# A change to a kernel

A Trainium2 kernel in raw Bass. Each change is traced through the code before it is run; then its result is given, and at the end why.

## The inputs

From the reference program:

~~~python
D_MODEL = 2048
BATCH = 1
SEQ = 512
DEPTH = 1
MIX_W = D_MODEL
ATT_W = MIX_W // 2
HEAD_DIM = 128
N_ATT_HEADS = ATT_W // HEAD_DIM
CONV_W = MIX_W // 4
CONV_TAPS = 3
POOL_W = MIX_W - ATT_W - CONV_W
POOL_WINDOWS = (2, 4, 8, 16)
POOL_GROUP = POOL_W // len(POOL_WINDOWS)
Q_BLOCK = 128
LN_EPS = 1e-5
DEEPNORM_ALPHA = (2 * DEPTH) ** 0.25
DEEPNORM_BETA = (8 * DEPTH) ** -0.25
IN_WIDTHS = (ATT_W, ATT_W, ATT_W, ATT_W, N_ATT_HEADS,
             CONV_W, CONV_W, CONV_W, CONV_W, POOL_W, POOL_W)
IN_W = sum(IN_WIDTHS)
IN_SPLITS = tuple(sum(IN_WIDTHS[:i + 1]) for i in range(len(IN_WIDTHS) - 1))
CHUNK = 64
D_MIX = D_MODEL
ATTN_WIDTH = D_MIX // 2
SSD_WIDTH = D_MIX - ATTN_WIDTH
ATTN_HEAD_DIM = 128
ATTN_Q_HEADS = ATTN_WIDTH // ATTN_HEAD_DIM
ATTN_KV_HEADS = 2
ROPE_THETA = 500000.0
ROPE_PARTIAL_DIV = 4
IDX_HEADS = 16
IDX_HEAD_DIM = 64
IDX_TOPK_MAX = 256
SSD_HEAD_DIM = 64
SSD_HEADS = SSD_WIDTH // SSD_HEAD_DIM
SSD_GROUPS = 4
SSD_STATE = 128
SSD_CONV = 4
def setup_inputs(seed=0):
    out = dict(first_inputs(seed))
    for name, value in second_inputs(seed + 1).items():
        if name != "x":
            out[name + "_2"] = value
    return out
def setup_inputs(seed=0):
    import zlib
    import numpy as np
    out = dict(_drawn_inputs(seed))
    spreads = {}
    factors = {'pool_scale': 4.027, 'conv_b_2': 8.0, 'd_skip_2': 2.692, 'ln_b_2': 5.569}
    for name, (base, spread) in spreads.items():
        noise = np.random.default_rng([zlib.crc32(name.encode()), seed]).standard_normal(out[name].shape)
        drawn = base * np.exp(spread * noise) if base else spread * noise
        out[name] = __import__('jax').numpy.asarray(drawn.astype(out[name].dtype))
    for name, factor in factors.items():
        out[name] = (out[name] * factor).astype(out[name].dtype)
    return out
~~~

## The kernel

This version passes the check below. Parts that the changes do not touch are left out, as marked.

~~~python
from contextlib import ExitStack, contextmanager
import concourse.bass as bass
from concourse import mybir
import numpy as np
P = 128
S = 512
D = 2048
QB = S // P
KT = D // P
UNIT = 1024
UK = UNIT // P
HEADS = 8
# ... lines 13 to 23 left out
T_CONV = T_HEAD1 + 4 * HEADS
T_POOL = T_CONV + 4 * 4
T_BACK1 = T_POOL + 2 * 4
T_MISC = T_BACK1 + 16
T_SSD = T_MISC + 1
T_IDX = T_SSD + 6 * GROUPS
T_KV = T_IDX + 8
T_HEAD2 = T_KV + 4
T_BACK2 = T_HEAD2 + 2 * HEADS
# ... lines 33 to 45 stand in the diff
    def __init__(self, eng, sem):
        self.eng, self.sem, self.n, self.off = eng, sem, 0, 0
    def __call__(self, ins):
        ins.then_inc(self.sem, 1)
        self.n += 1
        self.eng.wait_ge(self.sem, self.off + self.n)
# ... lines 52 to 62 left out
def tile_at(first, n, i=0, per=0):
    return (first + n) // 2 + i * (per // 2), (first + n) % 2
BACK_ORDER = [list(range(12)) + [15, 14, 13, 12], list(range(8, 16)) + list(range(8))]
def block_kernel(nc, x_t, x_rows, w_fg, stream, params, pool_w, ln1, ln2, rope_idx, rope_qk, out):
    fp32, fp32r = mybir.dt.float32, mybir.dt.float32r
    ACT, ALU, AX = mybir.ActivationFunctionType, mybir.AluOpType, mybir.AxisListType.X
    MULT, ADD, SUB, MIN, MAX = ALU.mult, ALU.add, ALU.subtract, ALU.min, ALU.max
    h_rows = nc.dram_tensor("h_rows", [S, D], fp32, kind="Internal").ap()
    with ExitStack() as ctx:
        def sb(name, shape, dt=fp32):
            return ctx.enter_context(nc.sbuf_tensor(name, shape, dt))
        def sem(name):
            return ctx.enter_context(nc.semaphore(name))
        planes_hi = sb("planes_hi", [P, KT, S], fp32r)
        planes_lo = sb("planes_lo", [P, KT, S], fp32r)
        feats = sb("feats", [P, KT, S])
        raw = sb("raw", [P, 4, UNIT])
        w_hi = sb("w_hi", [P, 4, UNIT], fp32r)
        w_lo = sb("w_lo", [P, 4, UNIT], fp32r)
        kT = sb("kT", [P, 2, S])
        vN = sb("vN", [P, 2, QB, P])
        qT = sb("qT", [P, S])
        vT = sb("vT", [P, S])
# ... lines 86 to 89 left out
        bias = sb("bias", [P, QB, S])
# ... lines 91 to 93 left out
        rope_q = sb("rope_q", [P, 2, S])
# ... lines 95 to 98 left out
        par = sb("par", [P, NPAR])
# ... lines 100 to 105 left out
        chunk_decay = sb("chunk_decay", [P, QB, 16])
# ... lines 107 to 111 left out
        rstd = sb("rstd", [P, QB, 2])
        top8 = sb("top8", [P, QB, 8])
        ea = sb("ea", [SSD_HEADS, 1])
        sqrt_table = sb("sqrt_table", [P, 1])
        causal = rope_q[:, 1, :]
        cum_row = rope_q[0:SSD_HEADS, 0, :]
# ... lines 118 to 123 stand in the diff
        fg_raw = vN[:, 0, 0, :].rearrange("p (k c) -> p k c", k=KT)
# ... lines 125 to 130 stand in the diff
        Z = [[probsT[:, 0, :], probsT[:, 1, :]], [feats[:, 4, :], feats[:, 5, :]]]
        LB = [tmp[:, :], probsT[:, 2, :]]
        EB = [probsT[:, 3, :], qT[:, :]]
        QI = [probs[:, 0, :], probs[:, 1, :], probs[:, 2, :], probs[:, 3, :], probsT[:, 0, :], probsT[:, 1, :],
              feats[:, 0, :], feats[:, 1, :]]
        RELU = [[tmp, qT, vT], [gT, probsT[:, 2, :], probsT[:, 3, :]]]
        banks = [ctx.enter_context(nc.psum_tensor(f"bank{i}", [P, S], fp32)) for i in range(8)]
# ... lines 138 to 143 stand in the diff
        acc_taken = sem("acc_taken")
        x_loaded = [sem(f"x_loaded{c}") for c in range(len(X_CUTS))]
        fg_loaded, fg_zeroed = sem("fg_loaded"), sem("fg_zeroed")
        first_hi, first_ready = sem("first_hi"), sem("first_ready")
        par_loaded, poolw_loaded = sem("par_loaded"), sem("poolw_loaded")
        rope_i_loaded, rope_q_loaded = sem("rope_i_loaded"), sem("rope_q_loaded")
        consts, waits_passed = sem("consts"), sem("waits_passed")
        plane_hi, planes_ready = sem("plane_hi"), sem("planes_ready")
        act_steps, dve_steps, pool_steps = sem("act_steps"), sem("dve_steps"), sem("pool_steps")
        fg_turn = sem("fg_turn")
        cum_ready, cum_turned = sem("cum_ready"), sem("cum_turned")
        cum_row_ready, cum_spread = sem("cum_row_ready"), sem("cum_spread")
        scores_done, logits_ready = sem("scores_done"), sem("logits_ready")
        probs_ready, probs_scaled = sem("probs_ready"), sem("probs_scaled")
        probs_turned, probsT_ready, pv_done = sem("probs_turned"), sem("probsT_ready"), sem("pv_done")
        gate_exp, feat_done = sem("gate_exp"), sem("feat_done")
        v_turned, v_ready = sem("v_turned"), sem("v_ready")
        pool_in, pool_done = sem("pool_in"), sem("pool_done")
        resid_loaded = [sem("resid_loaded0"), sem("resid_loaded1")]
        ln_loaded, rows_taken = sem("ln_loaded"), sem("rows_taken")
        var_ready, root_ready, rstd_ready = sem("var_ready"), sem("root_ready"), sem("rstd_ready")
# ... lines 165 to 170 stand in the diff
        relu_done = sem("relu_done")
        keys_found, keys_taken = sem("keys_found"), sem("keys_taken")
        k_roped, q_roped = sem("k_roped"), sem("q_roped")
        conv_done, silu_exp, silu_done = sem("conv_done"), sem("silu_exp"), sem("silu_done")
        ssd_mm, ssd_vec, ssd_exp = sem("ssd_mm"), sem("ssd_vec"), sem("ssd_exp")
# ... lines 176 to 178 left out
        def _(sp):
# ... lines 180 to 182 left out
            def load_x(c):
                k0, k1 = X_CUTS[c]
                sp.dma_start(feats[:, k0:k1, :], x_t[:, k0:k1, :]).then_inc(x_loaded[c], 16)
            sp.dma_start(fg_raw, w_fg).then_inc(fg_loaded, 16)
# ... lines 187 to 195 left out
            sp.wait_ge(first_ready, 2)
            load(1, 2)
            sp.wait_ge(first_ready, 3)
            load(1, 3)
            with sp.Fori(2, ROUNDS) as m:
# ... lines 201 to 207 stand in the diff
            def select(ap, op, fill, base, pattern, mult):
                step(nc.gpsimd.affine_select(out=ap, in_=ap, compare_op=op, fill=fill, base=base,
                                             pattern=pattern, channel_multiplier=mult))
            nc.gpsimd.memset(w_hi[:, 0:2, :].bitcast(fp32), 0.0).then_inc(fg_zeroed, 1)
# ... lines 212 to 221 left out
            def low_part(m, s):
                pool.wait_ge(hi_ready, 4 * m + s - 3)
                nc.gpsimd.tensor_sub(w_lo[:, s, :], raw[:, s, :], w_hi[:, s, :].bitcast(fp32)).then_inc(lo_ready, 1)
            def low_parts(start, end):
# ... lines 226 to 247 stand in the diff
                return nc.tensor.matmul(o, a, b, start=start, stop=stop)
            def turn(o, a):
                k = a.shape[0]
                return nc.tensor.transpose(o, a, ident[0:k, 0:k])
            def project_first():
                pe.wait_ge(first_ready, 2)
                for e in range(KT):
# ... lines 255 to 257 left out
                    pe.wait_ge(planes_ready, e + 1)
                    hi, lo = w_hi[:, 2 + u, P * k:P * k + P], w_lo[:, 2 + u, P * k:P * k + P]
                    mm(M[:, :], fg_w[:, e, :], planes_hi[:, e, :], e == 0, False)
                    fg_last = mm(M[:, :], fg_w[:, e, :], planes_lo[:, e, :], False, e == KT - 1)
                    if k == UK - 1:
                        fg_last.then_inc(unit_used, 1)
                    mm(ACC[1][:, :], hi, planes_hi[:, e, :], e == 0, False)
                    mm(ACC[1][:, :], hi, planes_lo[:, e, :], False, False)
                    last = mm(ACC[1][:, :], lo, planes_hi[:, e, :], False, e == KT - 1)
                last.then_inc(unit_used, 2)
            def project(tile, acc_before, planes_cut=None, between=None):
                m, p = tile
                if acc_before is not None:
                    pe.wait_ge(acc_taken, acc_before)
                for u in range(2):
                    s = 2 * p + u
                    pe.wait_ge(lo_ready, 4 * m + s - 3)
                    for k in range(UK):
                        e = u * UK + k
                        if planes_cut is not None:
                            pe.wait_ge(planes_ready, planes_cut(e))
                        hi, lo = w_hi[:, s, P * k:P * k + P], w_lo[:, s, P * k:P * k + P]
                        mm(ACC[p][:, :], hi, planes_hi[:, e, :], e == 0, False)
                        mm(ACC[p][:, :], hi, planes_lo[:, e, :], False, False)
                        last = mm(ACC[p][:, :], lo, planes_hi[:, e, :], False, e == KT - 1)
# ... lines 283 to 288 stand in the diff
                    mm(B[i][:, 0:n], qT[:, P * i:n], kT[:, g, 0:n]).then_inc(scores_done, 1)
            def head_turn(a):
                for i in range(QB):
                    pe.wait_ge(probs_scaled, 4 * a + i + 1)
                    for j in range(i + 1):
                        last = turn(B[j][:, P * i:P * i + P], probs[:, i, P * j:P * j + P])
                last.then_inc(probs_turned, 1)
            def head_pv(a, g, dst=O):
                pe.wait_ge(probsT_ready, a + 1)
                for j in range(QB):
                    last = mm(dst[:, P * j:S], vN[:, g, j, :], probsT[:, j, P * j:S], j == 0, j == QB - 1)
                last.then_inc(pv_done, 1)
            def turn_v(dst, src):
                for j in range(QB):
                    last = turn(dst[:, P * j:P * j + P], src[:, P * j:P * j + P])
                last.then_inc(v_turned, 1)
            def turn_and_spread(h):
                pe.wait_ge(acc_taken, T_HEAD1 + 4 * h + 3)
# ... lines 307 to 310 left out
                mm(O[:, :], ones[0:HEADS, :], cum_row[0:HEADS, :]).then_inc(cum_spread, 1)
            def attn_start1(a):
                pe.wait_ge(acc_taken, T_HEAD1 + 4 * a + 2)
# ... lines 314 to 349 left out
            def pool_window(g):
                pe.wait_ge(pool_in, 4 - g)
                mm(O[:, :], poolw[:, g, :], tmp[:, :]).then_inc(pool_done, 1)
# ... lines 353 to 363 left out
            def project_back(blk, first, after_unit, after_row_block):
                for db in range(4):
                    if db >= 2:
                        pe.wait_ge(rows_taken, 16 * blk + 4 * (db - 1))
                    for q in range(4 if db < 3 else 2):
                        m, p = tile_at(first, 4 * db + q)
                        for u in range(2):
                            s = 2 * p + u
                            pe.wait_ge(lo_ready, 4 * m + s - 3)
                            for k in range(2):
                                n = 4 * q + 2 * u + k
                                if db == 0:
                                    pe.wait_ge(planes_ready, (16 if blk == 0 else 48) + n + 1)
                                for r in range(QB):
                                    last = back_products(blk, db, n, s, k, r)
                            last.then_inc(unit_used, 1)
                            if db == 0 and 2 * q + u in after_unit:
                                after_unit[2 * q + u]()
                for r in range(QB):
                    for v in range(4):
                        m, p = tile_at(first, 14 + v // 2)
                        s = 2 * p + v % 2
                        if r == 0:
                            pe.wait_ge(lo_ready, 4 * m + s - 3)
                        for k in range(2):
                            last = back_products(blk, 3, 8 + 2 * v + k, s, k, r)
                        if r == QB - 1:
                            last.then_inc(unit_used, 1)
                        elif v == 3:
                            last.then_inc(rows_summed, 1)
# ... lines 394 to 416 stand in the diff
                for k, src in enumerate(srcs):
                    for i in range(QB):
# ... lines 419 to 424 stand in the diff
                pe.wait_ge(idx_roped, t + 1)
                for i in range(1, QB):
# ... lines 427 to 429 left out
                    for half in range(2):
# ... lines 431 to 433 left out
                        mm(SCORES[half][i - 1][:, 0:n], QI[t][lanes, P * i:n], k_idx[lanes, 0:n]).then_inc(idx_scored, 1)
            def ssd_tile(n):
                project(tile_at(T_SSD, n), T_SSD + n - SK - 1)
            def ssd_turn(g):
                xbc = XBC[g % 2]
                pe.wait_ge(silu_done, 6 * g + 4)
                for c in range(QB):
                    chunk = slice(P * c, P * c + P)
                    last = mm(B[0][:, chunk], xbc[:, 0, chunk], xbc[:, 1, chunk])
                last.then_inc(ssd_mm, 1)
                for src, dst in ((0, B[3]), (2, O), (3, M)):
# ... lines 445 to 449 left out
                    last.then_inc(ssd_mm, 1)
            def ssd_states(g):
                pe.wait_ge(ssd_vec, VEC_STEPS * g + 3)
                for c in range(QB - 1):
                    dst = (B[3] if c < 2 else O)[:, 256 * (c % 2):256 * (c % 2) + 256]
                    last = mm(dst, vT[:, P * c:P * c + P], states[:, c, :])
                last.then_inc(ssd_mm, 1)
            def ssd_spread(g, r):
                pe.wait_ge(ssd_vec, VEC_STEPS * g + (4, 6, 10, 13)[r])
                mm([M, O][r % 2][:, :], ones[0:SSD_HEADS, :], gT[0:SSD_HEADS, :]).then_inc(ssd_mm, 1)
            def ssd_head(g, r):
# ... lines 461 to 463 left out
                for c in range(QB):
                    chunk = slice(P * c, P * c + P)
                    last = mm(dst[lanes, chunk], xdt[:, c, 64 * r:64 * r + 64], L[:, chunk], True, c == 0)
                    if c:
                        last = mm(dst[lanes, chunk], states[:, c, 64 * r:64 * r + 64], E[:, chunk], False, True)
                last.then_inc(ssd_mm, 1)
            def ssd_squares(g):
                pe.wait_ge(ssd_vec, VEC_STEPS * g + 17)
                mm(M[:, :], ones[:, :], LB[0], True, False)
# ... lines 473 to 479 stand in the diff
                    ssd_turn(g)
                ssd_tile(6 * it + 1)
                if g < 0:
                    prepare()
                else:
# ... lines 485 to 491 stand in the diff
                    ssd_head(g, 0)
                    ssd_spread(g, 2)
                ssd_tile(6 * it + 4)
# ... lines 495 to 511 left out
            pe.wait_ge(acc_taken, T_KV + 4 - SK)
# ... lines 513 to 534 left out
        def _(act):
            step = Steps(act, act_steps)
            def signal(ins, s, value):
                ins.then_inc(s, 1)
                act.wait_ge(s, value)
# ... lines 540 to 546 left out
            def turn_round(tile, end=False):
                m, p = tile
                if not end:
                    for u in range(2):
                        round_unit(m + 1, 2 * p + u)
# ... lines 552 to 557 left out
            def head_exps(a):
                for i in range(QB):
                    n = P * (i + 1)
                    act.wait_ge(logits_ready, 4 * a + i + 1)
                    signal(nc.scalar.activation(probs[:, i, 0:n], probs[:, i, 0:n], ACT.Exp, bias=nmax[:, i:i + 1],
                                                scale=-1.0, accum_out=rowsum[:, i:i + 1]),
                           probs_ready, 4 * a + i + 1)
# ... lines 565 to 623 left out
            for n in range(4):
                for k, dst in enumerate((gT[:, :], padded[:, 16:16 + S])):
                    t = tile_at(T_POOL, 2 * n + k)
                    if 2 * n + k < 7:
                        turn_round(t)
                    if k == 0:
                        act.wait_ge(feat_done, HEADS + 4 + n)
# ... lines 631 to 637 stand in the diff
                    if n == KT - 1:
                        turn_round(tile_at(first, 0))
                        turn_round(tile_at(first, 1))
                        act.wait_ge(feat_done, 16 * (blk + 1))
                    cut_hi(BACK_ORDER[blk][n], 16 + 32 * blk + n + 1)
                    if n in after_cut:
                        after_cut[n]()
                def load_resid(db):
                    act.dma_start(resid[db % 2][:, :, :],
# ... lines 647 to 657 stand in the diff
                        load_resid(db + 1)
                    for q in ((2, 3), range(4), range(4), (0, 1))[db]:
                        t = tile_at(first, 4 * db + q)
                        turn_round(t, end=t[0] + 1 >= ROUNDS)
                step(nc.scalar.activation(sqrt_table[:, :], ones[:, 0:1], ACT.Sqrt))
                def root(r):
# ... lines 664 to 703 stand in the diff
            turn_round(tile_at(T_MISC, 0))
            take(tile_at(T_MISC, 0), gT[:, :], T_MISC - SK + 1)
            R = [probs[0:SSD_HEADS, k, :] for k in range(4)]
# ... lines 707 to 713 left out
            def ssd_tile(it, k):
                n = 6 * it + k
                t = tile_at(T_SSD, n)
                turn_round(t)
                if k == 0 and it >= 2:
                    ssd_root(it - 2)
                if it == GROUPS:
                    if k == 0:
                        act.wait_ge(feat_done, 16 + 2 * (it - 1))
                    take(t, QI[k], T_SSD - SK + n + 1)
                    return
                if k < 4:
                    if 4 * it + k:
                        act.wait_ge(conv_done, 4 * it + k)
                    take(t, padded[:, 16:16 + S], T_SSD - SK + n + 1)
                    act.wait_ge(conv_done, 4 * it + k + 1)
                    src = XBC[it % 2][:, k, :]
                else:
                    if it >= 2:
# ... lines 733 to 739 stand in the diff
                signal(nc.scalar.activation(gate[:, :], src, ACT.Exp, scale=-1.0), silu_exp, n + 1)
            def ssd_exps(g, r):
# ... lines 742 to 750 left out
            def relu_scores(t):
                for i in range(1, QB):
                    for half in range(2):
# ... lines 754 to 758 left out
                        signal(nc.scalar.activation(RELU[half][i - 1][:, 0:w], SCORES[half][i - 1][:, 0:w], ACT.Relu),
                               relu_done, n)
            for it in range(GROUPS + 1):
# ... lines 762 to 768 stand in the diff
            t = tile_at(T_IDX, 6)
            turn_round(t)
# ... lines 771 to 794 left out
            with step.loop(1, HEADS, 0) as h:
# ... lines 796 to 799 left out
                take(t, tmp[:, :], T_HEAD2 - SK + 2 * h + 1)
                t = tile_at(T_HEAD2, 1, h, 2)
                turn_round(t)
# ... lines 803 to 809 stand in the diff
            step = Steps(dve, dve_steps)
            def signal(ins, s, value):
                ins.then_inc(s, 1)
                dve.wait_ge(s, value)
# ... lines 814 to 817 left out
            def col(name, i=0):
                return par[:, at(PC[name] + i)]
# ... lines 820 to 822 left out
            def cut_lo(k, value):
                dve.wait_ge(plane_hi, value)
# ... lines 825 to 932 left out
            for n, g in enumerate((3, 2, 1, 0)):
# ... lines 934 to 937 left out
                dve.wait_ge(acc_taken, T_POOL + 2 * n + 2)
# ... lines 939 to 945 left out
                step(V.tensor_mul(tmp[:, 0:w - 1], src[:, 16:16 + w - 1], par[:, PC["inv_count"]:PC["inv_count"] + w - 1]))
# ... lines 947 to 953 left out
            def back_and_norm(blk, first):
                def take_rows(db, r):
                    signal(stt(feats[:, 4 * r + db, :], resid[db % 2][:, r, :], ALPHA, BACK_SETS[blk][db % 2][r][:, :],
                               MULT, ADD), rows_taken, 16 * blk + 4 * db + r + 1)
                    step(V.bn_stats(stats[:, r, db, :], feats[:, 4 * r + db, :]))
                def scales(r):
                    n = 4 * blk + r + 1
                    dve.wait_ge(root_ready, n)
                    step(V.reciprocal(rstd[:, r, 0:1], rstd[:, r, 0:1]))
                    signal(V.tensor_scalar(rstd[:, r, 1:2], mv[:, r, 0:1], rstd[:, r, 0:1], -1.0, MULT, MULT),
# ... lines 964 to 1004 stand in the diff
                waited()
                step(V.stream_shuffle(scratch[0:lanes, :], src[0:lanes, :], mask))
                step(V.tensor_mul(scratch[0:lanes, :], scratch[0:lanes, :], table[0:lanes, 1, :]))
                step(V.tensor_mul(dst[0:lanes, :], src[0:lanes, :], table[0:lanes, 0, :]))
                ins = V.tensor_add(dst[0:lanes, :], dst[0:lanes, :], scratch[0:lanes, :])
# ... lines 1010 to 1015 left out
            R = [probs[0:SSD_HEADS, k, :] for k in range(4)]
            dve.wait_ge(acc_taken, T_MISC - SK + 1)
            step(V.tensor_copy(R[0], gT[64:80, :]))
            step(V.tensor_scalar(R[0], R[0], par[0:SSD_HEADS, PC["dt_bias"]:PC["dt_bias"] + 1], None, ADD))
# ... lines 1020 to 1030 left out
            for c in range(QB):
                chunk, end = slice(P * c, P * c + P), P * c + P - 1
                ins = V.tensor_scalar(R[1][:, chunk], cumT[:, chunk], -1.0, cumT[:, end:end + 1], MULT, ADD)
# ... lines 1034 to 1040 left out
            for k, dst in enumerate((cumN, dtN, wN, ecumN, widxN)):
                ins = V.tensor_copy(dst[:, :, :], M[:, 64 * k:64 * k + 64].rearrange("p (c h) -> p c h", c=QB))
                if k < 4:
# ... lines 1044 to 1051 stand in the diff
                if it == GROUPS:
                    rope(QI[k], QI[k], P, rope_i, swap8, idx_roped, k + 1, padded[:, 16:16 + S])
                    return
                if k < 4:
# ... lines 1056 to 1058 left out
                    for c in (2, 1, 0):
                        ins = stt(dst, padded[:, 13 + c:13 + c + S], col("conv_w2", 4 * ch + c), dst, MULT, ADD)
# ... lines 1061 to 1095 left out
            def operands(g, r, value):
                dve.wait_ge(ssd_exp, EXP_STEPS * g + 2 * r + 2)
                L, E = LB[r % 2], EB[r % 2]
# ... lines 1099 to 1112 left out
            def ssd_gated(g):
                dve.wait_ge(ssd_mm, MM_STEPS * g + 13)
                for t in range(2):
# ... lines 1116 to 1118 left out
                    ins = V.tensor_mul(sq, z, z)
# ... lines 1120 to 1128 left out
            for it in range(GROUPS + 1):
# ... lines 1130 to 1134 left out
                if it >= 2:
                    ssd_normed(it - 2)
                if it >= 1:
# ... lines 1138 to 1144 stand in the diff
                    dve.wait_ge(ssd_mm, MM_STEPS * g + 6)
                    pick_row(g, 1, 6)
                    segments(g, 0, 7)
# ... lines 1148 to 1153 left out
                if it == 1:
                    dve.wait_ge(rope_i_loaded, 16)
# ... lines 1156 to 1161 stand in the diff
                    segments(g, 2, 12)
                    operands(g, 1, 13)
                silu_tile(6 * it + 3)
# ... lines 1165 to 1173 left out
            def sum_scores(t):
                for i in range(1, QB):
                    for half in range(2):
# ... lines 1177 to 1180 left out
                        if t == 0 and half == 0:
                            ins = V.tensor_scalar(bias[:, i, 0:w], relu, wi, None, MULT)
                        else:
                            ins = stt(bias[:, i, 0:w], relu, wi, bias[:, i, 0:w], MULT, ADD)
                        signal(ins, idx_summed, n)
            def rope_q_idx(t):
                dve.wait_ge(acc_taken, T_IDX - SK + t + 1)
# ... lines 1188 to 1241 left out
    half = rot // 2
# ... lines 1243 to 1261 left out
def kernel(**inputs):
# ... lines 1263 to 1288 left out
    par = np.zeros((P, NPAR), np.float32)
    def put(name, x):
        par[:x.shape[0], PC[name]:PC[name] + x.shape[1]] = x
    put("b_f", a["b_f"][0][:, None])
    put("conv_w", a["conv_w"][0].reshape(3, 4, P).transpose(2, 1, 0).reshape(P, 12))
    put("pool_scale", a["pool_scale"][0].reshape(4, P).T)
    put("conv_w2", np.stack([a["conv_w_2"][0][:, c:c + P] for c in xbc_tiles]).transpose(2, 0, 1).reshape(P, 64))
    put("conv_b2", np.stack([a["conv_b_2"][0][c:c + P] for c in xbc_tiles]).T)
    put("dt_bias", a["dt_bias_2"][0][:, None])
# ... lines 1298 to 1303 stand in the diff
        "x_t": np.ascontiguousarray(x.T.reshape(KT, P, S).transpose(1, 0, 2)),
        "x_rows": x,
        "w_fg": np.ascontiguousarray(w1[:, 4096:4104].reshape(KT, P, 8).transpose(1, 0, 2)),
# ... lines 1307 to 1321 left out
~~~

## The check

Each version is built for the chip and then run in the instruction-level simulator with its race detector on. The run must end, and the outputs must be finite and agree with the reference within bounds. A version can fail by a data race, a semaphore race, a deadlock, NaN or inf, wrong values, a read of memory that it has not written, or a refusal by the build. The simulator fills memory that was never written with NaN and refuses most reads of bytes that still belong to an earlier tile.

## Change 1, to the kernel above

~~~diff
--- before.py
+++ after.py
@@ -33,13 +33,14 @@
 T_END = T_BACK2 + 16
 ROUNDS = T_END // 2
 NORM_CUTS = [(0, 1024, 1536, D)] * (QB - 1) + [(0, 640, 1344, D)]
-STORES = 16 * 3
+HALF = D // 2
+STORED = [16 * QB, 16 * QB + 16 * 3 * QB]
 BACK_TILES = 16
 X_CUTS = [(0, 2), (2, 4), (4, 8), (8, 12), (12, KT)]
 PC = {}
 NPAR = 0
 for _name, _n in (("b_f", 1), ("conv_w", 12), ("pool_scale", 4), ("conv_w2", 64), ("conv_b2", 16),
-                  ("dt_bias", 1), ("a_log", 1), ("d_skip", 8), ("norm_w", 8), ("inv_count", 16)):
+                  ("dt_bias", 1), ("a_log", 1), ("d_skip", 8), ("norm_w", 8), ("inv_count", 16), ("ln1_g", KT), ("ln1_b", KT)):
     PC[_name] = NPAR
     NPAR += _n
 class Steps:
@@ -118,6 +119,8 @@
         poolw = probsT[:, 0, :].rearrange("p (g d) -> p g d", g=4)
         gamma = probsT[:, :, :].rearrange("p a b -> p (a b)")
         beta = wide[:, :]
+        gamma1 = [kT[:, 0, :], kT[:, 1, :], rope_q[:, 0, :], rope_q[:, 1, :]]
+        beta1 = [vN[:, 0, :, :].rearrange("p j n -> p (j n)"), vN[:, 1, :, :].rearrange("p j n -> p (j n)"), qT, vT]
         xdt = wide[:, 0:1024].rearrange("p (c f) -> p c f", c=QB)
         states = wide[:, 1024:2048].rearrange("p (c f) -> p c f", c=QB)
         resid = [bias, probs]
@@ -125,6 +128,10 @@
         fg_w = w_hi[:, 0:2, :].rearrange("p s (k c) -> p (s k) c", c=P)
         def norm_part(r, i):
             return feats[:, 4 * r:4 * r + 4, :].rearrange("p a b -> p (a b)")[:, NORM_CUTS[r][i]:NORM_CUTS[r][i + 1]]
+        def row(r):
+            return feats[:, 4 * r:4 * r + 4, :].rearrange("p a b -> p (a b)")
+        def half_row(r, i):
+            return row(r)[:, HALF * i:HALF * i + HALF]
         rope_i = feats[:, 6:8, :]
         k_idx = vN[:, 1, :, :].rearrange("p j n -> p (j n)")
         XBC = [probs, feats]
@@ -138,6 +145,7 @@
         ACC, B, O, M = banks[0:2], banks[2:6], banks[6], banks[7]
         SETS = [B, [ACC[1], ACC[0], O, M]]
         BACK_SETS = [SETS, SETS[::-1]]
+        TURNED = [B, B, [O, M, B[0], B[1]], [B[2], B[3], O, M]]
         SCORES = [[B[1], B[2], B[3]], [B[0], O, M]]
         raw_loaded = [sem(f"raw_loaded{s}") for s in range(4)]
         hi_ready, lo_ready, unit_used = sem("hi_ready"), sem("lo_ready"), sem("unit_used")
@@ -165,6 +173,8 @@
         rows_scaled, rows_normed = sem("rows_scaled"), sem("rows_normed")
         rest_normed, rows_summed = sem("rest_normed"), sem("rows_summed")
         rows_turned, rows_stored = sem("rows_turned"), sem("rows_stored")
+        rest_scaled, act_scaled, bank_scaled = sem("rest_scaled"), sem("act_scaled"), sem("bank_scaled")
+        ln1_loaded = [sem(f"ln1_loaded{db}") for db in range(4)]
         prep_turn, prep_turned = sem("prep_turn"), sem("prep_turned")
         prep_ready, decay_spread = sem("prep_ready"), sem("decay_spread")
         idx_roped, idx_scored, idx_summed = sem("idx_roped"), sem("idx_scored"), sem("idx_summed")
@@ -201,7 +211,7 @@
                 for s in range(4):
                     sp.wait_ge(lo_ready, 4 * m + s - 7)
                     load(m, s)
-            sp.wait_ge(rows_stored, 2 * STORES * QB)
+            sp.wait_ge(rows_stored, STORED[1])
         @block.gpsimd
         def _(pool):
             step = Steps(pool, pool_steps)
@@ -226,22 +236,15 @@
                 with pool.Fori(start, end) as m:
                     for s in range(4):
                         low_part(m, s)
-            def norm_rows(blk):
-                pool.wait_ge(ln_loaded, 32 * (blk + 1))
+            def norm_rows2():
+                pool.wait_ge(ln_loaded, 32)
                 for r in range(QB):
-                    n, part = 4 * blk + r + 1, norm_part(r, 0)
-                    pool.wait_ge(rows_scaled, n)
+                    part = norm_part(r, 0)
+                    pool.wait_ge(rows_scaled, QB + r + 1)
                     step(nc.gpsimd.tensor_mul(part, part, gamma[:, 0:NORM_CUTS[r][1]]))
                     nc.gpsimd.tensor_add(part, part, beta[:, 0:NORM_CUTS[r][1]]).then_inc(rows_normed, 1)
-            m = T_MISC // 2
-            low_parts(1, m)
-            low_part(m, 0)
-            low_part(m, 1)
-            norm_rows(0)
-            low_part(m, 2)
-            low_part(m, 3)
-            low_parts(m + 1, ROUNDS)
-            norm_rows(1)
+            low_parts(1, ROUNDS)
+            norm_rows2()
         @block.tensor
         def _(pe):
             def mm(o, a, b, start=True, stop=True):
@@ -283,6 +286,25 @@
                     last.then_inc(unit_used, 1)
                     if u == 0 and between is not None:
                         between()
+            def project_half(tile, half, acc_before=None):
+                m, p = tile
+                if acc_before is not None:
+                    pe.wait_ge(acc_taken, acc_before)
+                tokens = slice(256 * half, 256 * half + 256)
+                for u in range(2):
+                    s = 2 * p + u
+                    if half == 0:
+                        pe.wait_ge(lo_ready, 4 * m + s - 3)
+                    for k in range(UK):
+                        e = u * UK + k
+                        if e % 4 == 0:
+                            pe.wait_ge(planes_ready, 32 + 4 * (2 * half + 1) + e // 4 + 1)
+                        hi, lo = w_hi[:, s, P * k:P * k + P], w_lo[:, s, P * k:P * k + P]
+                        mm(ACC[p][:, tokens], hi, planes_hi[:, e, tokens], e == 0, False)
+                        mm(ACC[p][:, tokens], hi, planes_lo[:, e, tokens], False, False)
+                        last = mm(ACC[p][:, tokens], lo, planes_hi[:, e, tokens], False, e == KT - 1)
+                    if half == 1:
+                        last.then_inc(unit_used, 1)
             def head_scores(g):
                 for i in range(QB):
                     n = P * (i + 1)
@@ -394,23 +416,32 @@
                         if (r, v) in after_row_block:
                             after_row_block[r, v]()
             def turn_rows(r):
-                pe.wait_ge(rows_normed, r + 1)
-                pe.wait_ge(rest_normed, 2 * r + 2)
+                pe.wait_ge(rows_scaled, r + 1)
+                pe.wait_ge(rest_scaled, r + 1)
                 if r == 0:
                     pe.wait_ge(rows_taken, 12)
-                if r == 1:
+                if r == 2:
                     pe.wait_ge(rows_taken, 16)
-                if r >= 2:
-                    pe.wait_ge(planes_ready, 32 + 4 * (r - 1))
                 for b in range(4):
+                    if r == 1:
+                        pe.wait_ge(planes_ready, 32 + b + 1)
+                    if r == 2 and b >= 2:
+                        pe.wait_ge(planes_ready, 32 + 4 + b - 1)
+                    if r == 3:
+                        pe.wait_ge(planes_ready, 32 + 4 + b + 3)
                     for k in range(4):
-                        last = turn(SETS[r % 2][b][:, P * k:P * k + P], feats[:, 4 * r + b, P * k:P * k + P])
+                        last = turn(TURNED[r][b][:, P * k:P * k + P], feats[:, 4 * r + b, P * k:P * k + P])
                     last.then_inc(rows_turned, 1)
-            project_back(0, T_BACK1, {0: lambda: pool_window(0)}, {(3, 0): lambda: turn_rows(0)})
-            for r in range(1, QB):
-                turn_rows(r)
+            project_back(0, T_BACK1, {0: lambda: pool_window(0)},
+                         {(2, 0): lambda: turn_rows(0), (3, 2): lambda: turn_rows(1)})
             SK = BACK_TILES
-            project(tile_at(T_MISC, 0), T_MISC - SK - 1, lambda e: 32 + 4 * (QB - 1) + e // 4 + 1)
+            pe.wait_ge(rows_taken, 14)
+            project_half(tile_at(T_MISC, 0), 0, T_MISC - SK - 1)
+            turn_rows(2)
+            project_half(tile_at(T_SSD, 0), 0)
+            turn_rows(3)
+            project_half(tile_at(T_MISC, 0), 1)
+            project_half(tile_at(T_SSD, 0), 1)
             def prepare():
                 pe.wait_ge(prep_turn, 5)
                 srcs = [cumT[:, :]] + [probs[0:SSD_HEADS, k, :] for k in range(4)]
@@ -419,6 +450,7 @@
                         c = 64 * k + 16 * i
                         last = turn(M[:, c:c + 16], src[:, P * i:P * i + P])
                 last.then_inc(prep_turned, 1)
+            def spread_decay():
                 pe.wait_ge(prep_ready, 1)
                 mm(O[:, 0:64], last_row[:, :], ecumN[:, :, :].rearrange("p c h -> p (c h)")).then_inc(decay_spread, 1)
             def idx_scores(t):
@@ -473,7 +505,8 @@
                 mm(M[:, :], ones[:, :], LB[1], False, True).then_inc(ssd_mm, 1)
             for it in range(GROUPS + 1):
                 g = it - 1
-                ssd_tile(6 * it)
+                if it:
+                    ssd_tile(6 * it)
                 if g >= 1:
                     ssd_squares(g - 1)
                 if g >= 0:
@@ -485,7 +518,9 @@
                     ssd_states(g)
                     ssd_spread(g, 0)
                 ssd_tile(6 * it + 2)
-                if g >= 0:
+                if g < 0:
+                    spread_decay()
+                else:
                     ssd_spread(g, 1)
                 ssd_tile(6 * it + 3)
                 if g >= 0:
@@ -631,7 +666,7 @@
                     take(t, dst, T_POOL + 2 * n + k + 1)
                     if k == 0:
                         exp_gate(HEADS + 4 + n + 1)
-            def back_and_norm(blk, first, rows_in, ln, dst, after_cut):
+            def back_and_norm(blk, first, rows_in, after_cut):
                 act.wait_ge(unit_used, 2 * first)
                 act.wait_ge(feat_done, 16 * blk + 15)
                 for n in range(KT):
@@ -647,11 +682,16 @@
                                   rows_in[:, S * db:S * db + S].rearrange("(m p) d -> p m d", p=P))\
                         .then_inc(resid_loaded[db % 2], 16)
                 if blk:
-                    act.wait_ge(rows_stored, STORES * QB)
+                    act.wait_ge(rows_stored, STORED[0])
                 load_resid(0)
                 load_resid(1)
-                act.dma_start(gamma, ln[0:1, :].to_broadcast([P, D])).then_inc(ln_loaded, 16)
-                act.dma_start(beta, ln[1:2, :].to_broadcast([P, D])).then_inc(ln_loaded, 16)
+                if blk:
+                    for db in range(4):
+                        cols = slice(S * db, S * db + S)
+                        act.dma_start(gamma1[db][:, :], ln1[0:1, cols].to_broadcast([P, S])).then_inc(ln1_loaded[db], 16)
+                        act.dma_start(beta1[db][:, :], ln1[1:2, cols].to_broadcast([P, S])).then_inc(ln1_loaded[db], 16)
+                    act.dma_start(gamma, ln2[0:1, :].to_broadcast([P, D])).then_inc(ln_loaded, 16)
+                    act.dma_start(beta, ln2[1:2, :].to_broadcast([P, D])).then_inc(ln_loaded, 16)
                 for db in range(4):
                     if db in (1, 2):
                         act.wait_ge(rows_taken, 16 * blk + 4 * db)
@@ -664,40 +704,61 @@
                     n = 4 * blk + r + 1
                     act.wait_ge(var_ready, n)
                     signal(nc.scalar.activation(rstd[:, r, 0:1], mv[:, r, 1:2], ACT.Sqrt, bias=EPS), root_ready, n)
-                def scale_rows(r):
-                    n, part = 4 * blk + r + 1, norm_part(r, 0)
+                def scale_rows(r, part):
+                    n = 4 * blk + r + 1
                     act.wait_ge(rstd_ready, n)
                     signal(nc.scalar.activation(part, part, ACT.Identity, bias=rstd[:, r, 1:2], scale=rstd[:, r, 0:1]),
                            rows_scaled, n)
                 def store_rows(r):
-                    n = 4 * blk + r + 1
-                    for i, ready, value in ((1, rest_normed, 2 * n - 1), (0, rows_normed, n), (2, rest_normed, 2 * n)):
+                    for i, ready, value in ((1, rest_normed, 2 * r + 1), (0, rows_normed, r + 1),
+                                            (2, rest_normed, 2 * r + 2)):
                         act.wait_ge(ready, value)
-                        act.dma_start(dst[P * r:P * r + P, NORM_CUTS[r][i]:NORM_CUTS[r][i + 1]], norm_part(r, i))\
+                        act.dma_start(out[P * r:P * r + P, NORM_CUTS[r][i]:NORM_CUTS[r][i + 1]], norm_part(r, i))\
                             .then_inc(rows_stored, 16)
                 def cut_turned(r):
                     for b in range(4):
-                        act.wait_ge(rows_turned, 4 * r + b + 1)
+                        n, bank = 4 * r + b + 1, TURNED[r][b]
+                        if b < 2:
+                            act.wait_ge(rows_turned, n)
+                            for k in range(4):
+                                cols, e = bank[:, P * k:P * k + P], 4 * b + k
+                                ins = nc.scalar.activation(cols, cols, ACT.Identity,
+                                                           bias=par[:, PC["ln1_b"] + e:PC["ln1_b"] + e + 1],
+                                                           scale=par[:, PC["ln1_g"] + e:PC["ln1_g"] + e + 1])
+                            signal(ins, act_scaled, 2 * r + b + 1)
+                        else:
+                            act.wait_ge(bank_scaled, 2 * r + b - 1)
                         signal(nc.scalar.activation(
                             planes_hi[:, 4 * b:4 * b + 4, P * r:P * r + P],
-                            SETS[r % 2][b][:, :].rearrange("p (k n) -> p k n", k=4), ACT.Copy),
-                            plane_hi, 32 + 4 * r + b + 1)
-                for r in range(QB):
-                    root(r)
-                    scale_rows(r)
-                    if blk == 0 and r == 2:
-                        cut_turned(0)
-                    if blk and r:
-                        store_rows(r - 1)
+                            bank[:, :].rearrange("p (k n) -> p k n", k=4), ACT.Copy), plane_hi, 32 + n)
+                def store_z(r):
+                    act.wait_ge(rest_scaled, r + 1)
+                    act.dma_start(h_rows[P * r:P * r + P, :], row(r)).then_inc(rows_stored, 16)
                 if blk == 0:
+                    root(0)
+                    scale_rows(0, half_row(0, 0))
+                    root(1)
+                    scale_rows(1, half_row(1, 0))
+                    cut_turned(0)
+                    root(2)
+                    scale_rows(2, half_row(2, 0))
                     turn_round(tile_at(first, 14))
-                    for r in range(1, QB):
-                        cut_turned(r)
+                    cut_turned(1)
                     turn_round(tile_at(first, 15))
-                    for r in range(QB - 1):
-                        store_rows(r)
-                store_rows(QB - 1)
-            back_and_norm(0, T_BACK1, x_rows, ln1, h_rows, {1: lambda: turn_round(tile_at(T_POOL, 7))})
+                    root(3)
+                    scale_rows(3, half_row(3, 0))
+                    cut_turned(2)
+                    cut_turned(3)
+                    for r in range(QB):
+                        store_z(r)
+                else:
+                    for r in range(QB):
+                        root(r)
+                        scale_rows(r, norm_part(r, 0))
+                        if r:
+                            store_rows(r - 1)
+                    store_rows(QB - 1)
+            back_and_norm(0, T_BACK1, x_rows, {1: lambda: turn_round(tile_at(T_POOL, 7))})
             SK = BACK_TILES
             act.wait_ge(planes_ready, 48)
             act.dma_start(rope_q[:, :, :], rope_qk).then_inc(rope_q_loaded, 16)
@@ -733,7 +794,7 @@
                         act.wait_ge(feat_done, 16 + 2 * (it - 1))
                     src = Z[it % 2][k - 4]
                     if it == 1:
-                        act.wait_ge(rows_stored, STORES * QB)
+                        act.wait_ge(rows_stored, STORED[0])
                     take(t, src, T_SSD - SK + n + 1)
                 if n:
                     act.wait_ge(silu_done, n)
@@ -762,7 +823,7 @@
                 for k in range(6):
                     ssd_tile(it, k)
                     if it == 1 and k == 0:
-                        act.wait_ge(rows_stored, STORES * QB)
+                        act.wait_ge(rows_stored, STORED[0])
                         act.dma_start(rope_i, rope_idx).then_inc(rope_i_loaded, 16)
                     if it and 1 <= k <= 4:
                         ssd_exps(it - 1, k - 1)
@@ -803,7 +864,7 @@
                 act.wait_ge(feat_done, 16 + 2 * GROUPS + h)
                 take(t, gT[:, :], T_HEAD2 - SK + 2 * h + 2)
                 exp_gate(17 + h)
-            back_and_norm(1, T_BACK2, h_rows, ln2, out, {3: lambda: head_exps(2 * HEADS - 1)})
+            back_and_norm(1, T_BACK2, h_rows, {3: lambda: head_exps(2 * HEADS - 1)})
         @block.vector
         def _(dve):
             V = nc.vector
@@ -964,41 +1025,77 @@
                            rstd_ready, n)
                 def norm_rows(r):
                     c = NORM_CUTS[r][1]
-                    rest = feats[:, 4 * r:4 * r + 4, :].rearrange("p a b -> p (a b)")[:, c:D]
+                    rest = row(r)[:, c:D]
                     step(stt(rest, rest, mv[:, r, 0:1], gamma[:, c:D], SUB, MULT))
                     for i in (1, 2):
                         part = norm_part(r, i)
                         signal(stt(part, part, rstd[:, r, 0:1], beta[:, NORM_CUTS[r][i]:NORM_CUTS[r][i + 1]], MULT, ADD),
-                               rest_normed, 2 * (4 * blk + r) + i)
-                def cut_turned(r):
-                    for b in range(4):
-                        n = 32 + 4 * r + b + 1
-                        dve.wait_ge(plane_hi, n)
-                        signal(V.tensor_sub(planes_lo[:, 4 * b:4 * b + 4, P * r:P * r + P],
-                                            SETS[r % 2][b][:, :].rearrange("p (k n) -> p k n", k=4),
-                                            planes_hi[:, 4 * b:4 * b + 4, P * r:P * r + P].bitcast(fp32)),
-                               planes_ready, n)
-                for db in range(3):
-                    dve.wait_ge(resid_loaded[db % 2], 16 * (2 * blk + db // 2 + 1))
-                    dve.wait_ge(unit_used, 2 * (first + 4 * db + 4))
-                    for r in range(QB):
-                        take_rows(db, r)
-                dve.wait_ge(resid_loaded[1], 16 * (2 * blk + 2))
-                dve.wait_ge(ln_loaded, 32 * (blk + 1))
-                for r in range(QB):
+                               rest_normed, 2 * r + i)
+                def row_done(r):
                     if r < QB - 1:
                         dve.wait_ge(rows_summed, (QB - 1) * blk + r + 1)
                     else:
                         dve.wait_ge(unit_used, 2 * (first + 16))
                     take_rows(3, r)
                     signal(V.bn_aggr(mv[:, r, :], stats[:, r, :, :]), var_ready, 4 * blk + r + 1)
-                    scales(r)
-                    if blk == 0 and r == QB - 1:
-                        cut_turned(0)
-                    norm_rows(r)
+                def scale_rest(r):
+                    part = half_row(r, 1)
+                    signal(V.tensor_scalar(part, part, rstd[:, r, 0:1], rstd[:, r, 1:2], MULT, ADD), rest_scaled, r + 1)
+                def scale_turned(r):
+                    for b in (2, 3):
+                        dve.wait_ge(rows_turned, 4 * r + b + 1)
+                        for k in range(4):
+                            cols, e = TURNED[r][b][:, P * k:P * k + P], 4 * b + k
+                            ins = V.tensor_scalar(cols, cols, col("ln1_g", e), col("ln1_b", e), MULT, ADD)
+                        signal(ins, bank_scaled, 2 * r + b - 1)
+                def cut_turned(r):
+                    for b in range(4):
+                        n = 32 + 4 * r + b + 1
+                        dve.wait_ge(plane_hi, n)
+                        signal(V.tensor_sub(planes_lo[:, 4 * b:4 * b + 4, P * r:P * r + P],
+                                            TURNED[r][b][:, :].rearrange("p (k n) -> p k n", k=4),
+                                            planes_hi[:, 4 * b:4 * b + 4, P * r:P * r + P].bitcast(fp32)),
+                               planes_ready, n)
+                def finish_resid(db):
+                    dve.wait_ge(resid_loaded[db % 2], 16 * (2 * blk + db // 2 + 1))
+                    if blk:
+                        x = resid[db % 2][:, :, :]
+                        dve.wait_ge(ln1_loaded[db], 32)
+                        step(V.tensor_mul(x, x, gamma1[db][:, :].unsqueeze(1).to_broadcast([P, QB, S])))
+                        step(V.tensor_add(x, x, beta1[db][:, :].unsqueeze(1).to_broadcast([P, QB, S])))
+                for db in range(3):
+                    finish_resid(db)
+                    dve.wait_ge(unit_used, 2 * (first + 4 * db + 4))
+                    for r in range(QB):
+                        take_rows(db, r)
+                finish_resid(3)
                 if blk == 0:
-                    for r in range(1, QB):
-                        cut_turned(r)
+                    row_done(0)
+                    scales(0)
+                    scale_rest(0)
+                    row_done(1)
+                    scales(1)
+                    scale_rest(1)
+                    scale_turned(0)
+                    row_done(2)
+                    cut_turned(0)
+                    scales(2)
+                    scale_rest(2)
+                    scale_turned(1)
+                    row_done(3)
+                    cut_turned(1)
+                    scales(3)
+                    scale_rest(3)
+                    scale_turned(2)
+                    cut_turned(2)
+                    scale_turned(3)
+                    cut_turned(3)
+                else:
+                    dve.wait_ge(ln_loaded, 32)
+                    for r in range(QB):
+                        row_done(r)
+                        scales(r)
+                        norm_rows(r)
             back_and_norm(0, T_BACK1)
             SK = BACK_TILES
             def rope(dst, src, lanes, table, mask, ins_signal, value, scratch):
@@ -1044,8 +1141,9 @@
                     step(ins)
                 else:
                     signal(ins, prep_ready, 1)
-            dve.wait_ge(decay_spread, 1)
-            step(V.tensor_copy(chunk_decay[:, :, :], O[:, 0:64].rearrange("p (c h) -> p c h", c=QB)))
+            def take_decay():
+                dve.wait_ge(decay_spread, 1)
+                step(V.tensor_copy(chunk_decay[:, :, :], O[:, 0:64].rearrange("p (c h) -> p c h", c=QB)))
             def silu_tile(n):
                 it, k = divmod(n, 6)
                 dve.wait_ge(acc_taken, T_SSD - SK + n + 1)
@@ -1138,7 +1236,7 @@
                     ssd_rows(g)
                     pick_row(g, 0, 4)
                 if it == 1:
-                    dve.wait_ge(rows_stored, STORES * QB)
+                    dve.wait_ge(rows_stored, STORED[0])
                 silu_tile(6 * it)
                 if it >= 1:
                     ssd_carry(g)
@@ -1156,6 +1254,8 @@
                     rope(k_idx, k_idx, 64, rope_i, swap8, None, 0, bias[:, 0, :])
                     step(V.tensor_copy(k_idx[64:128, :], k_idx[0:64, :]))
                 silu_tile(6 * it + 2)
+                if it == 0:
+                    take_decay()
                 if it >= 1:
                     dve.wait_ge(ssd_mm, MM_STEPS * g + 9)
                     pick_row(g, 3, 11)
@@ -1298,6 +1398,8 @@
     put("a_log", a["a_log_2"][0][:, None])
     put("d_skip", np.repeat(a["d_skip_2"][0], 64).reshape(8, P).T)
     put("norm_w", a["ssd_norm_w_2"][0].reshape(8, P).T)
+    put("ln1_g", a["ln_g"][0].reshape(KT, P).T)
+    put("ln1_b", a["ln_b"][0].reshape(KT, P).T)
     put("inv_count", np.broadcast_to(np.float32(1) / np.arange(1, 17, dtype=np.float32), (P, 16)))
     x = a["x"][0]
     arrays = {
~~~

### Trace

1. The diff in order.
 - Constants: `HALF` = 1024, `STORED` = [64, 256], and `par` gains `ln1_g`, `ln1_b` (32 columns).
 - Aliases: `gamma1` on `kT`/`rope_q`, `beta1` on `vN`/`qT`/`vT`; `row`, `half_row`; bank table `TURNED`.
 - Semaphores: `rest_scaled`, `act_scaled`, `bank_scaled`, `ln1_loaded[0..3]`.
 - SP: final wait. Pool: one `low_parts(1, ROUNDS)`, then `norm_rows2`.
 - PE: `project_half`, new `turn_rows`, callbacks at (2,0) and (3,2), `spread_decay` moved, SSD tile 0 moved.
 - ACT: unscaled rows stored to `h_rows`; scaling in PSUM; ln1 loads in block 1.
 - DVE: `scale_rest`, `scale_turned`, `finish_resid`, `take_decay`. Host: two `put` lines.

2. Store counts. `store_z` makes 4 DMAs of +16, giving 64 = `STORED[0]`. Block 1 makes 3 x 4 DMAs, 192 more, giving 256 = `STORED[1]`. Each wait takes a full sum, and block 1 stores only after ACT passed 64.

3. Other counts. `ln_loaded` is now raised only in block 1: 2 x 16 = 32, waited at 32 by Pool and DVE. Pool waits `rows_scaled` 5..8, which ACT signals as 4*1+r+1. `rows_normed` 1..4 and `rest_normed` 2r+1, 2r+2 start from zero since block 0 no longer raises them. `act_scaled` 2r+b+1 for b=0,1 gives 1,2,3..8; `bank_scaled` 2r+b-1 for b=2,3 gives 1..8. `resid_loaded[0]` in block 1 waits 48 then 64, `[1]` the same: consistent with two loads per block.

4. Tile numbers. `project_first` uses slots 2,3 of round 0, so heads start at tile 1; that gives T_BACK1=57, T_MISC=73 (m=36, p=1), T_SSD=74 (m=37, p=0). The removed Pool code split round 36 after slot 1, which agrees.

5. Does PE stall at `turn_rows(0)`, called at (2,0)? It needs `rows_scaled` 1, `rest_scaled` 1, `rows_taken` 12. `rows_summed` 1 came at (0,3); DVE runs `row_done(0)`, `scales(0)`, `scale_rest(0)`; ACT runs `root(0)`, `scale_rows(0)`. ACT's preceding `turn_round` calls cover tiles 12 and 13, already used. It proceeds.

6. `turn_rows(1)` at (3,2) rewrites B[0..3], waiting `planes_ready` 33..36. DVE first passes `scale_turned(0)` (`rows_turned` 3,4) and `row_done(2)` (`rows_summed` 3, at (2,3)), then `cut_turned(0)`. ACT's `cut_turned(0)` waits `rows_turned` 1,2 and `bank_scaled` 1,2. All precede (3,2) or need nothing later from PE.

7. ACT then does `turn_round(tile 14)`, needing the units at (3,0),(3,1), which were issued before the callback. `cut_turned(1)` needs `bank_scaled` 3,4, given by `scale_turned(1)` before DVE blocks in `row_done(3)` on `unit_used`. `turn_round(15)` needs (3,3), issued after `turn_rows(1)`. No cycle.

8. Bank reuse for r=2: O, M need `rows_taken` 16; B[0], B[1] wait 37, 38, the r=1 cuts of those banks. For r=3: B[2], B[3] wait 39, 40; O, M wait 41, 42, the r=2 cuts. Each `planes_ready` follows the matching `plane_hi`, so both ACT and DVE are off the bank. The callbacks run amid accumulation in O and M, but transpose into B, so no `first_mm` clears a live group and no bank is shared.

9. Are planes overwritten while still read? `cut_turned(0)` writes token columns 0:128 after a transpose issued in row block 2; `cut_turned(1)` writes 128:256 after one in block 3. The Trainium skill's TensorE page says matmuls complete in program order, so the r=0 and r=1 products are finished. The body of `back_products` is left out; its output bank per r implies tokens of block r.

10. `project_half`: half 0 waits 37..40, half 1 waits 45..48; these are rows 1 and 3 for feature group e//4. ACC[1] and ACC[0] were freed by `rows_taken` 13 and 14. Does half 1's start clear half 0? The Trainium skill's PSUM page says a start clears bits over the bank, not data; half 0 has no later addition, so its sum stays. `unit_used` is raised on half 1 only, MISC twice then SSD twice, the old order. Weights of tile 74 are rounded by `turn_round(15)`, before ACT's `root(3)`; `lo_ready` 145,146 follow. Pool no longer pauses.

11. End of the chain: DVE `scales(3)` after `cut_turned(1)`, ACT `scale_rows(3)`, `cut_turned(2)`, `cut_turned(3)`; PE needs `rows_scaled` 4 only at `turn_rows(3)`. It drains.

12. Moved decay: PE writes O after SSD tile 2, waiting `prep_ready`. Could `ssd_turn(0)` overwrite O before `take_decay`? It waits `silu_done` 4, which DVE raises at tile 3, after `take_decay` and its step. M and O were last cut at 48 and 47, before half 1 ends. PE's tiles 1 and 2 need ACT's takes of MISC and SSD 0, neither behind the decay. First use of `chunk_decay` is at it=1.

13. ln1 loads in block 1 overwrite `kT`, `rope_q`, `vN`, `qT`, `vT`. ACT has passed `feat_done` 32 (24+h for the last head), which follows that head's PE and DVE reads. `beta`/`gamma` load at the old spot.

14. Values: stored z is (x-mean)*rstd; `finish_resid` multiplies and adds per column of db before any `take_rows` of that db, so each residual is complete. After the transpose, partition p of chunk e=4b+k is feature 128e+p, matching `reshape(KT, P).T`. Both halves 0:1024 and 1024:2048 are scaled once.

15. Legality: in-place fp32 PSUM writes by ACT and DVE are allowed; pointer scalars share fp32. The broadcast view through `unsqueeze(1).to_broadcast` is a read with step 0. `par` grows 128 bytes; the total cannot be formed since allocations are left out. ACT's first read of the new `par` columns comes after ACT's own wait on `par_loaded`, which is left out.

16. Forecast: the riskiest new access is the r=3 transpose into O and M while cuts of r=2 are live, closed by `pe.wait_ge(planes_ready, 32 + 4 + b + 3)`. Nothing printed fails; a pass is expected, with residual risk in unseen allocations and the broadcast helper.

Verdict before the run: it passes the check (chance of passing: 84 in 100).

### Result

The version passed the check. It also gave the right result on a Trainium2 chip.

## Why change 1 passed

A near version deadlocked:

~~~text
DeadlockException: Deadlock detected!
simulate(): machine quiescent with 16 timeline(s) still parked — deadlock:
  core 0 I-10211: parked on SemWait { wait: SyncWait { sync_type: semaphore, id: 157, ant_name: Some("rows_turned"), wait_mode: sem_ge_imm, wait_value: Some(11), wait_reg: None }, receive_overhead_ns: 7 }
  core 0 I-11978: parked on SemWait { wait: SyncWait { sync_type: semaphore, id: 105, ant_name: Some("lo_ready"), wait_mode: sem_ge_reg, wait_value: None, wait_reg: Some("SP_tmp_93") }, receive_overhead_ns: 0 }
[cut]
~~~

From that version to this one:

~~~diff
--- before.py
+++ after.py
@@ -295,5 +295,5 @@
                     s = 2 * p + u
                     if half == 0:
-                        pe.wait_ge(lo_ready, 4 * m + s + 1)
+                        pe.wait_ge(lo_ready, 4 * m + s - 3)
                     for k in range(UK):
                         e = u * UK + k
~~~

The easiest place to break is PE's first half product, issued before `turn_rows(2)`. With `T_HEAD1` = 1 (its line is left out; `project_first` implies it), `T_MISC` is tile 73: m=36, slots 2 and 3. `pe.wait_ge(lo_ready, 4 * m + s - 3)` asks for 143 and 144. Those weights come from `turn_round(tile_at(first, 14))`, which ACT issues before `cut_turned(1)`, so nothing PE still owes is needed. SSD tile 0 asks for 145 and 146, fed by `turn_round(tile_at(first, 15))`.

The near version asks for `4 * m + s + 1`, one round further: 147 and 148. Those belong to round 37, slots 2 and 3, which ACT rounds only in `turn_round(tile_at(T_MISC, 0))`, after `back_and_norm`. ACT cannot get there, since `cut_turned(2)` needs `rows_turned` 9 from `turn_rows(2)`, which stands behind the blocked PE wait. DVE's `scale_turned(2)` waits for 4*2+2+1 = 11, the printed `rows_turned` value. SP's parked `lo_ready` wait is likely its load loop, starved by the same stop; PE's own entry is not in the lines printed.

The deciding rule comes from the code: a wait ahead of `turn_rows(2)` may count only increments that do not depend on it.

The trace in hindsight. The forecast was right. Steps 7, 10 and 11 decided it: the chain of ACT, DVE and PE drains, and step 10 places the rounding of tile 74 before `root(3)` with `lo_ready` 145 and 146. It does not write out the pair for MISC, 143 and 144, where the near version stops; step 7's `turn_round(tile 14)` supplies them.

No conclusion is found false. Step 13's bracket is off by one: 24+h for the last head, h = 7, is 31, and the 32 is the wait `16 * (blk + 1)` at `n == KT - 1`. Step 4 infers the first head tile, step 9 the body of `back_products`, and step 15 leaves the space total and the wait on `par_loaded` open. The pass settles the build doubts, space and the `unsqueeze(1).to_broadcast` operand; the separate chip run gave the right result.

To carry over. When a product is moved ahead of work that other engines wait for, recompute each of its semaphore targets as a round and slot, and check that the engine producing that increment reaches it without needing the work now queued behind the wait.
